# A change to a kernel

A Trainium2 kernel in Tile. Each change is traced through the code before it is run; then its result is given, and at the end why.

## The inputs

From the reference program:

~~~python
D_MODEL = 1024
BATCH = 1
SEQ = 512
DEPTH = 2
MEM_LEN = 256
HEAD_DIM = 64
N_SB_HEADS = 8
N_FOX_HEADS = 8
N_MEM_HEADS = 4
MEM_HEAD_DIM = 128
SB_W = N_SB_HEADS * HEAD_DIM
FOX_W = N_FOX_HEADS * HEAD_DIM
MEM_W = N_MEM_HEADS * MEM_HEAD_DIM
N_BRANCH = 3
IN_W = 3 * SB_W + 3 * FOX_W + N_FOX_HEADS + MEM_W
D_FF = ((8 * D_MODEL // 3 + 127) // 128) * 128
Q_BLOCK = 128
RMS_EPS = 1e-6
kernel_name = 'hybrid_sb_fox_mem_macaron'
_drawn_inputs = setup_inputs
def setup_inputs(seed: int = 0) -> dict:
    key = jax.random.key(seed)
    ks = jax.random.split(key, 32)
    L = DEPTH
    def w(k, shape, fan_in):
        return jax.random.normal(k, shape, jnp.float32) * (fan_in ** -0.5)
    def gain(k, shape):
        return 1.0 + 0.05 * jax.random.normal(k, shape, jnp.float32)
    return {
        'x': jax.random.normal(ks[0], (BATCH, SEQ, D_MODEL), jnp.float32),
        'mem': jax.random.normal(ks[1], (BATCH, MEM_LEN, D_MODEL), jnp.float32),
        'ffn1_pre_g': gain(ks[2], (L, D_MODEL)),
        'ffn1_post_g': gain(ks[3], (L, D_MODEL)),
        'ffn1_w_gate': w(ks[4], (L, D_MODEL, D_FF), D_MODEL),
        'ffn1_w_up': w(ks[5], (L, D_MODEL, D_FF), D_MODEL),
        'ffn1_w_down': w(ks[6], (L, D_FF, D_MODEL), D_FF),
        'mix_pre_g': gain(ks[7], (L, D_MODEL)),
        'mix_post_g': gain(ks[8], (L, D_MODEL)),
        'w_in': w(ks[9], (L, D_MODEL, IN_W), D_MODEL),
        'b_forget': 2.0 + 0.5 * jax.random.normal(ks[10], (L, N_FOX_HEADS), jnp.float32),
        'mem_norm_g': gain(ks[11], (D_MODEL,)),
        'w_mem_kv': w(ks[12], (L, D_MODEL, 2 * MEM_W), D_MODEL),
        'w_gate': w(ks[13], (L, D_MODEL, N_BRANCH * D_MODEL), D_MODEL),
        'b_gate': 0.02 * jax.random.normal(ks[14], (L, N_BRANCH * D_MODEL), jnp.float32),
        'w_br_sb': w(ks[15], (L, SB_W, D_MODEL), SB_W),
        'w_br_fox': w(ks[16], (L, FOX_W, D_MODEL), FOX_W),
        'w_br_mem': w(ks[17], (L, MEM_W, D_MODEL), MEM_W),
        'w_out': w(ks[18], (L, D_MODEL, D_MODEL), D_MODEL),
        'ffn2_pre_g': gain(ks[19], (L, D_MODEL)),
        'ffn2_post_g': gain(ks[20], (L, D_MODEL)),
        'ffn2_w_gate': w(ks[21], (L, D_MODEL, D_FF), D_MODEL),
        'ffn2_w_up': w(ks[22], (L, D_MODEL, D_FF), D_MODEL),
        'ffn2_w_down': w(ks[23], (L, D_FF, D_MODEL), D_FF),
    }
def setup_inputs(seed=0):
    import zlib
    import numpy as np
    out = dict(_drawn_inputs(seed))
    spreads = {}
    factors = {'mem_norm_g': 5.854, 'b_gate': 7.169}
    for name, (base, spread) in spreads.items():
        noise = np.random.default_rng([zlib.crc32(name.encode()), seed]).standard_normal(out[name].shape)
        drawn = base * np.exp(spread * noise) if base else spread * noise
        out[name] = __import__('jax').numpy.asarray(drawn.astype(out[name].dtype))
    for name, factor in factors.items():
        out[name] = (out[name] * factor).astype(out[name].dtype)
    return out
~~~

## The kernel

This version passes the check below. Parts that the changes do not touch are left out, as marked.

~~~python
import itertools
from contextlib import ExitStack, contextmanager
import concourse.bass as bass
import concourse.tile as tile
from concourse import mybir
from concourse.masks import make_identity
from concourse._compat import with_exitstack
F32 = mybir.dt.float32
F32R = mybir.dt.float32r
BF16 = mybir.dt.bfloat16
AF = mybir.ActivationFunctionType
ALU = mybir.AluOpType
AX = mybir.AxisListType
PSUM = bass.MemoryType.PSUM
P = 128
# ... lines 16 to 45 left out
):
    nc = tc.nc
    _, S, D = x.shape
    M = mem.shape[1]
    L = w_in.shape[0]
    NT = S // P
    ND = D // P
    MT = M // P
# ... lines 54 to 59 left out
    FC = 8
# ... lines 61 to 65 left out
    sb = ctx.enter_context(tc.tile_pool(name="sb", bufs=1))
    ps = ctx.enter_context(tc.tile_pool(name="ps", bufs=1, space=PSUM))
    nc.scalar.preload_act_table_set("natural_log_exp_and_others")
    ident = cst.tile([P, P], F32, name="ident")
    make_identity(nc, ident)
    ident16 = ident[:].bitcast(BF16)[:, 1::2]
    eps_t = cst.tile([P, 1], F32, name="eps_t")
    nc.vector.memset(eps_t[:], D * EPS)
    one_t = cst.tile([P, 1], F32, name="one_t")
    nc.vector.memset(one_t[:], 1.0)
    causal16 = cst.tile([P, P], BF16, name="causal16")
    begins16 = cst.tile([P, S], BF16, name="begins16")
# ... lines 78 to 84 stand in the diff
        return stile([P, 2, S], tag, name)
    def pbank(tag, name):
        return ps.tile([P, S], F32, tag=tag, bufs=4, name=name)
    gain_srcs = (ffn1_pre_g, ffn1_post_g, mix_pre_g, mix_post_g, ffn2_pre_g, ffn2_post_g)
    memg = cst.tile([P, ND], F32, name="memg")
    nbgate = cst.tile([P, L, 3 * ND], F32, name="nbgate")
    bfor = cst.tile([NH, L], F32, name="bfor")
    nbfor = cst.tile([NH, L], F32, name="nbfor")
    def vectors():
        vecs, n = tmp("vecs"), L * 3 * ND
        nc.gpsimd.dma_start(vecs[0:ND, 0:P], mem_norm_g.rearrange("(d p) -> d p", p=P))
        nc.gpsimd.dma_start(vecs[0:n, P:2 * P], b_gate.rearrange("l (d p) -> (l d) p", p=P))
        yield 0.0
        pt = pbank("z", "vecs_t")
        nc.tensor.transpose(pt[:, 0:ND], vecs[0:ND, 0:P], ident[0:ND, 0:ND])
        nc.tensor.transpose(pt[:, P:P + n], vecs[0:n, P:2 * P], ident[0:n, 0:n])
        nc.scalar.copy(memg[:], pt[:, 0:ND])
# ... lines 102 to 107 left out
    def more_constants():
        later = tc.keep_in_program_order
        t0 = tmp("c0")
# ... lines 111 to 121 left out
        for c in (0, 32, 64, 96):
            later(nc.vector.tensor_scalar(t1[c:c + 8, :8], ident[c:c + 8, c:c + 8], -1.0, None, ALU.mult))
# ... lines 124 to 126 left out
        nc.gpsimd.tensor_scalar(nbfor[:], bfor[:], -1.0, None, ALU.mult)
    @contextmanager
    def in_order(*engines):
# ... lines 130 to 133 left out
        at = next(k for k in reversed(range(len(traced))) if traced[k] is mark or traced[k].name == mark.name) + 1
        nosync = mybir.DependencyInfo(mybir.DependencyClass.NoSync, mybir.DependencyReason.DATA)
        for e in engines:
            prev = next((i for i in reversed(traced[:at]) if i.engine == e.engine), None)
            for i in traced[at:]:
                if i.engine == e.engine:
                    if prev is not None:
# ... lines 141 to 144 left out
    def split(h_ap, l_ap, src, scale=None, later=False):
        if scale is None:
            both = [nc.scalar.copy(h_ap, src)]
            make = lambda: nc.vector.tensor_tensor(l_ap, src, h_ap.bitcast(F32), ALU.subtract)
        else:
            both = [nc.scalar.activation(h_ap, src, AF.Copy, scale=scale)]
            make = lambda: nc.vector.scalar_tensor_tensor(l_ap, src, scale, h_ap.bitcast(F32), ALU.mult, ALU.subtract)
        if later:
            return make
        both.append(make())
        if Q.pinned:
            for ins in both:
                tc.keep_in_program_order(ins)
# ... lines 158 to 161 left out
    def sigmoid_neg(t, z, bias):
        log1p_exp(t, z, bias=bias)
        nc.vector.scalar_tensor_tensor(t, z, bias, t, ALU.add, ALU.max)
        nc.scalar.activation(t, t, AF.Exp, scale=-1.0)
    def mm3(pt, lh, ll, rh, rl, start, stop, free=False):
        nc.tensor.matmul(pt, lh, rh, start=start, stop=False, skip_group_check=free)
        nc.tensor.matmul(pt, lh, rl, start=False, stop=False, skip_group_check=free)
        nc.tensor.matmul(pt, ll, rh, start=False, stop=stop, skip_group_check=free)
    def gemm(pt, units, m, act, ks=None):
        last = sum(un.nk for un in units) - 1
        for un in units:
            for k in range(un.nk):
                kk = un.k0 + k
                if ks is not None and kk not in ks:
                    continue
                c = slice(m * P, (m + 1) * P)
                ah, al = act(kk)
                mm3(pt, un.h[:, k, c], un.l[:, k, c], ah, al, kk == 0, kk == last)
# ... lines 180 to 185 left out
    class Unit:
        def __init__(self, src, k0, nk, c0, ncol, name, scale=None):
            self.tags, self.place = ("wh", "wl"), "raw"
            self.src, self.k0, self.nk, self.c0, self.ncol, self.name, self.scale = src, k0, nk, c0, ncol, name, scale
            self.h = self.raw = None
        def waits(self):
            return self.raw is None and self.h is None
        def ring(self):
            return self.place == "raw"
        def fetch(self):
            if not self.waits():
                return
            Q.fetched += self.ring()
            self.raw = stile([P, self.nk, self.ncol], self.place, "raw_" + self.name, F32)
            nc.sync.dma_start(self.raw[:], self.src[self.k0 * P:(self.k0 + self.nk) * P, self.c0:self.c0 + self.ncol]
                              .rearrange("(k p) c -> p k c", p=P))
        def load(self):
            if self.h is not None:
                return
            self.fetch()
            self.split_from(self.raw[:])
            self.loaded()
        def loaded(self):
            self.raw = None
            if self.ring():
                Q.fetched -= 1
            Q.fetch_ahead()
        def split_from(self, raw, **how):
            shape = [P, self.nk, self.ncol]
            if isinstance(self.tags, str):
                both = stile([P, 2] + shape[1:], self.tags, "w_" + self.name)
                self.h, self.l = both[:, 0], both[:, 1]
            else:
                self.h = stile(shape, self.tags[0], "wh_" + self.name)[:]
                self.l = stile(shape, self.tags[1], "wl_" + self.name)[:]
            return split(self.h, self.l, raw, scale=self.scale, **how)
    class BlockUnit(Unit):
        BLOCKS = ((0, 0), (1, 0), (0, 0), None, None, (0, 1), (1, 0))
        def __init__(self, n, src, rows, k0, nk, ncol, keep, name, pair=None):
            super().__init__(src, k0, nk, 0, ncol, name)
            self.n, self.rows, self.keep, self.fetched = n, rows, keep, False
            self.pair = pair
        def waits(self):
            return not self.fetched
        def ring(self):
            return self.BLOCKS[self.n] is not None
        def block(self, dst, b):
            r = (b[0] * self.rows + self.k0) * P
            src, c = (self.src, b[1] * self.ncol) if self.pair is None else (self.pair[b[1]], self.c0)
            return nc.sync.dma_start(dst, src[r:r + self.nk * P, c:c + self.ncol].rearrange("(k p) c -> p k c", p=P))
        def fetch(self):
            if self.fetched:
                return
            self.fetched = True
            if self.n == 2:
                tc.keep_in_program_order(self.block(self.keep.get(0, self.k0), (0, 1)))
            if self.n == 3:
                tc.keep_in_program_order(self.block(self.keep.get(1, self.k0), (1, 1)))
            if self.ring():
                Q.fetched += 1
                self.raw = stile([P, self.nk, self.ncol], "raw", "raw_" + self.name, F32)
                self.block(self.raw[:], self.BLOCKS[self.n])
        def load(self):
            if self.h is not None:
                return
            self.fetch()
            t = self.keep.get(0, self.k0) if self.n >= 2 else None
            b = self.keep.get(1, self.k0) if self.n >= 3 else None
            if self.n < 2:
                src = self.raw[:]
            elif self.n == 2:
                nc.vector.tensor_tensor(t, t, self.raw[:], ALU.subtract)
                src = t
            elif self.n == 3:
                nc.vector.tensor_tensor(t, b, t, ALU.subtract)
                src = t
            elif self.n == 4:
                src = b
            elif self.n == 5:
                nc.vector.tensor_tensor(b, b, self.raw[:], ALU.subtract)
                src = b
            else:
                ins = (t, self.raw[:]) if self.pair is None else (self.raw[:], t)
                nc.vector.tensor_tensor(t, *ins, ALU.subtract)
                src = t
            self.split_from(src)
# ... lines 272 to 277 stand in the diff
            self.make, self.got = make, {}
        def get(self, *key):
            if key not in self.got:
                self.got[key] = self.make(*key)
            return self.got[key]
    def wpair(src, ktiles, c0, name, scale=None):
        return [Unit(src, k, min(4, ktiles - k), c0, 256, f"{name}_{k}", scale) for k in range(0, ktiles, 4)]
    class Queue:
        AHEAD = 4
        def __init__(self):
            self.jobs, self.at, self.gen, self.hold = [], 0, None, False
            self.chains, self.t = [], 0.0
            self.fetched = 0
            self.pinned = False
            self.since = 0.0
        def add(self, units, run, ready=None):
            self.jobs.append((units, run, ready))
            return len(self.jobs)
        def step(self, limit):
            while True:
                if self.gen is None:
# ... lines 299 to 301 left out
                    if ready is not None and not ready():
                        return None
                    for un in units:
                        un.load()
# ... lines 306 to 314 left out
        def load_ahead(self, n=AHEAD):
            ahead, i = 0, self.at + 1
            while i < len(self.jobs) and ahead < n:
                for un in self.jobs[i][0]:
                    un.load()
# ... lines 320 to 322 left out
        def load_next(self, n):
            for units, _, _ in self.jobs[self.at + 1:]:
                for un in units:
                    if un.h is None:
                        if n == 0:
                            return
                        un.load()
                        n -= 1
        def fetch_ahead(self):
            for units, _, _ in self.jobs[self.at:]:
                for un in units:
                    if un.waits():
                        if un.ring() and self.fetched == BUFS["raw"]:
                            return
                        un.fetch()
        def until(self, n):
            while self.at < n and self.step(n) is not None:
                pass
        def past(self, n, us_, limit):
            self.until(n)
            while self.at == n and self.since < us_ and self.step(limit) is not None:
                pass
        def spawn(self, chain):
            self.chains.append([self.t, chain])
        def weave(self, chain, limit, must=0):
            self.chains, self.t = [], 0.0
            if chain is not None:
                self.spawn(chain)
            while self.chains or self.at < must:
                c = min(self.chains, key=lambda c: c[0]) if self.chains else None
                if c is not None and c[0] <= self.t:
                    kind, us_ = next(c[1], (None, 0.0))
                    if kind is None:
                        self.chains.remove(c)
                    elif kind == "pe":
# ... lines 358 to 362 left out
                if dt is not None:
# ... lines 364 to 367 left out
    Q = Queue()
    hT = []
    hsave = nc.dram_tensor("hsave", (NT, P, D), F32, kind="Internal").ap()
    mn_saved = nc.dram_tensor("mn_saved", (2, P, ND, M), F32, kind="Internal").ap()
# ... lines 372 to 377 left out
    def rstd(st, a, b=None, pre=None):
        s, m, y, w = st[:, a:a + 1], st[:, 3:4], st[:, 4:5], st[:, 5:6]
        if pre is not None:
            nc.scalar.activation(y, s, AF.Ln, bias=st[:, pre:pre + 1])
            nc.vector.tensor_scalar(m, s, st[:, pre:pre + 1], None, ALU.add)
        elif b is None:
# ... lines 384 to 388 left out
        nc.scalar.activation(y, y, AF.Exp, scale=-0.5)
        nc.vector.scalar_tensor_tensor(w, m, y, y, ALU.mult, ALU.mult)
        nc.vector.scalar_tensor_tensor(y, w, -3.0, y, ALU.add, ALU.mult)
        return y
    class Sub:
        def __init__(self, name, g_post, g_pre, half, tag, slack=0.0):
            self.slack = slack
            self.name, self.g_post, self.g_pre, self.half, self.tag = name, g_post, g_pre, half, tag
            self.done, self.us = set(), []
# ... lines 398 to 401 left out
        def gains(self, quick=False):
            if quick:
                ones, rows = tmp("ones")[0:1, 0:P], [tmp(f"grow{hf}")[0:1] for hf in range(2)]
                nc.vector.memset(ones, 1.0)
                i, l = self.g_pre
                for row, c in zip(rows, HF):
                    nc.scalar.dma_start(row, gain_srcs[i][l:l + 1, c])
                self.gq = stile([P, D], self.tag, "gq" + self.name, F32)
                self.spread = [pbank("mm", f"gq{self.name}_{hf}") for hf in range(2)]
                for pt, row in zip(self.spread, rows):
                    tc.keep_in_program_order(nc.tensor.matmul(pt[:], ones, row, start=True, stop=True))
            if self.g_post is not None:
                self.gp = gain_row(*self.g_post, self.tag, "gp" + self.name)
            if self.g_pre is not None and not quick:
# ... lines 416 to 420 left out
        def scaled(self, dst, src, hf):
            c = RS * (0.5 if self.half else 1.0)
            nc.vector.scalar_tensor_tensor(dst, src, c, self.gp[:, HF[hf]], ALU.mult, ALU.mult)
# ... lines 424 to 430 left out
        def last_part(self, t, hf, c, pt, i):
# ... lines 432 to 434 left out
            nc.vector.scalar_tensor_tensor(fc, pt, RS * (0.5 if self.half else 1.0), self.gp[:, HF[hf]][:, c],
                                           ALU.mult, ALU.mult)
# ... lines 437 to 440 left out
            for hc in (HF[1 - hf], *(slice(HF[hf].start + p.start, HF[hf].start + p.stop) for p in HALVES)):
                nc.vector.scalar_tensor_tensor(h[:, hc], f[:, hc], r, h[:, hc], ALU.mult, ALU.add)
                nc.sync.dma_start(out[0, t * P:(t + 1) * P, hc], h[:, hc])
        def residual(self, t):
            r = rstd(self.sf[t], 0, 1)
            f, h = self.fs[t], hT[t]
            if self.g_pre is None:
                for c in HF:
                    nc.vector.scalar_tensor_tensor(h[:, c], f[:, c], r, h[:, c], ALU.mult, ALU.add)
                    nc.sync.dma_start(out[0, t * P:(t + 1) * P, c], h[:, c])
            else:
                nc.vector.scalar_tensor_tensor(h[:], f[:], r, h[:], ALU.mult, ALU.add)
                self.squared(h[:], self.sh[t], 0, f[:])
        def normed(self, t, parts=(FULL_D,)):
            r = rstd(self.sh[t], 0)
            for c in parts:
                nc.vector.scalar_tensor_tensor(self.fs[t][:, c], hT[t][:, c], r, self.gq[:, c], ALU.mult, ALU.mult)
        def turned(self, t):
            self.alloc()
            ts_ = slice(t * P, (t + 1) * P)
            for hf in range(2):
                pt = pbank("z", f"ut{self.name}_{t}_{hf}")
# ... lines 463 to 465 left out
                split(self.us[hf][:, :, 0, ts_], self.us[hf][:, :, 1, ts_],
                      pt[:].rearrange("p (e q) -> p e q", e=4), scale=RS)
            self.done.add(t)
        def chain(self, t):
            self.residual(t)
            if self.g_pre is not None:
                yield ("wait", W_H)
                self.normed(t)
                yield ("wait", W_U[t] + self.slack)
                self.turned(t)
                yield ("pe", 0.9)
    W_H, W_U = 4.8, (8.0, 7.0, 7.0, 5.7)
    TG = (0, 4, 8, 12)
# ... lines 479 to 485 stand in the diff
        act = lambda k, c=FULL: quad_act(src.us)(k, c)
        def silu(f, pg):
            s = tmp(f"s{name}_{f}")
            nc.scalar.activation(s[:], pg[:], AF.Silu)
            return s
        def hidden(f, pg, pu):
            s = silu(f, pg) if pg is not None else st.pop(("silu", f))
            nc.vector.tensor_tensor(s[:], pu[:], s[:], ALU.mult)
            t = blk("q" if f < EARLY + 2 else "o", f"hid{name}_{f}")
            hid[f] = t[:, 0], t[:, 1]
            split(*hid[f], s[:])
            if f == NF - 1:
                tc.keep_in_program_order(nc.scalar.preload_act_table_set("natural_log_exp_and_others"))
        def pair(f):
            i = f // 2
            if i not in hr:
                hr[i] = stile([P, 2, S], HR[i], f"hr{name}_{i}", F32)
            return hr[i]
        def whole(i, j):
            t = st["r", i, j] = stile([P, 4, S // 2], "f", f"r{name}_{i}{j}", F32)
            nc.vector.tensor_tensor(t[:], src.us[j][:, :, 0, HALVES[i]].bitcast(F32),
                                    src.us[j][:, :, 1, HALVES[i]].bitcast(F32), ALU.add)
        def block_sum(n, to, a, b, op, tag):
            r = st["r", to // 10, to % 10][:]
            nc.vector.tensor_tensor(r, *(st["r", x // 10, x % 10][:] for x in (a, b)), op)
            st["a", n] = r, tag
# ... lines 512 to 532 stand in the diff
        def input_block(n, k, e):
            c = slice(e * P, (e + 1) * P)
            if n in (0, 1, 6):
                i = n // 6
                t, c = src.us[(0, 1, None, None, None, None, 1)[n]], slice(i * S // 2 + c.start, i * S // 2 + c.stop)
                return t[:, k, 0, c], t[:, k, 1, c]
            t = st["ag", n]
            return t[:, 0, k, c], t[:, 1, k, c]
        def seeds(tag, name, parts):
            banks = [pbank(tag, f"{name}_{e}") for e in range(len(parts))]
# ... lines 543 to 579 stand in the diff
                u = st.pop(("hid", f, i))
                for b in range(2):
                    f2 = f + 2 * b
                    pt = pbank("mm" if f == TG[-1] else "z", f"th{name}_{f2}_{i}")
                    for m in range(2):
                        for e in range(2):
                            nc.tensor.transpose(pt[:, (2 * m + e) * P:(2 * m + e + 1) * P],
                                                u[:, e, (2 * b + m) * P:(2 * b + m + 1) * P], ident[:])
                    yield 0.45
# ... lines 589 to 603 stand in the diff
                for t in range(NT):
                    nc.sync.dma_start(hsave[t], hT[t][:])
        def halved(f, ug, uu, half):
            if half == 0:
                st["p"] = [pbank("mm", f"p{x}{name}_{f + m}") for x in "gu" for m in range(2)]
            else:
                Q.hold, Q.pinned = False, True
                Q.load_ahead()
                Q.pinned = False
                next(summed)
            c = HALVES[half]
            for uns, pts in ((ug, st["p"][:2]), (uu, st["p"][2:])):
                for low in (False, True):
                    for un in uns:
                        for k, (m, pt) in itertools.product(range(un.nk), enumerate(pts)):
                            kk, cols = un.k0 + k, slice(m * P, (m + 1) * P)
                            wh, wl = un.h[:, k, cols], un.l[:, k, cols]
                            ah, al = act(kk, c)
                            if low:
                                nc.tensor.matmul(pt[:, c], wh, al, start=False, stop=False, skip_group_check=True)
                                nc.tensor.matmul(pt[:, c], wl, ah, start=False, stop=kk == ND - 1, skip_group_check=True)
                            else:
                                nc.tensor.matmul(pt[:, c], wh, ah, start=kk == 0, stop=False, skip_group_check=True)
# ... lines 627 to 630 left out
        def gates(f, ug, ahead=False):
            st[f] = [pbank("mm", f"pg{name}_{f + m}") for m in range(2)]
# ... lines 633 to 636 left out
        def ups(f, uu):
            for m in range(2):
                pu = pbank("mm", f"pu{name}_{f + m}")
                yield from gemm(pu[:], uu, m, act)
                hidden(f + m, st[f][m], pu)
        def down_out(t, hf, pt, seeded):
            if seeded:
# ... lines 644 to 647 left out
        def first_factor(ci, n):
# ... lines 649 to 652 left out
            for b in range(2):
# ... lines 654 to 658 left out
                elif n == 3:
                    nc.vector.tensor_tensor(s, s, a(0, 0), ALU.subtract)
                elif n == 4:
                    nc.vector.tensor_tensor(s, a(0, 1), s, ALU.subtract)
                elif n == 5:
                    nc.vector.tensor_tensor(s, a(0, 0), a(1, 0), ALU.subtract)
                from_ = a(*((0, 0), (0, 1), None, None, None, None, (1, 1))[n]) if n in (0, 1, 6) else s
                split(h[:, two], l[:, two], from_, scale=-1.0 if n == 6 else None)
            st["a", ci, n] = h, l
        SUM = (0, 1, 2, 0, 2, 0, 0)
        TO = ((0, 0), (0, 0), (1, 1), (0, 1), (0, 1), (1, 1), (1, 0))
        def product(ci, n, uns):
            if n == 0 and ci == 0:
                dst.begin()
            if n < 6:
                first_factor(ci, ORDER[ORDER.index(n) + 1])
            if n in (0, 2):
                st["b", SUM[n]] = [pbank("z", f"pd{name}_{ci}_{n}_{e}") for e in range(2)]
            pts = st["b", SUM[n]]
            h, l = st["a", ci, n]
            opens, ends = n in (0, 2), n in (1, 4, 6)
            for un in uns:
                for k in range(un.nk):
                    kk = un.k0 + k
                    for e in range(2):
                        c = slice(e * P, (e + 1) * P)
                        mm3(pts[e][:], h[:, kk, c], l[:, kk, c], un.h[:, k], un.l[:, k], opens and kk == 0,
                            ends and kk == FC // 2 - 1, free=True)
                        yield 3 * S * PE_US
            i, hf = TO[n]
            for e in range(2):
                f = dst.fs[2 * i + e][:, HF[hf]]
                if n == 1 or ci == 0 and n in (0, 2, 3, 6):
                    nc.scalar.copy(f, pts[e][:])
                else:
                    nc.vector.tensor_tensor(f, f, pts[e][:], ALU.add)
            if n == 4:
                st["b", 1] = seeds("z", f"pd{name}_{ci}_1", [dst.fs[e][:, HF[0]] for e in range(2)])
        def products(ci):
            def make(i, k0):
                if k0 == 0:
                    st["bt", i] = stile([P, 2, 2, S], "k", f"bt{name}_{i}", F32)
                return st["bt", i][:, k0 // 2]
            keep, w = Keep(make), wd[l, ci * FC * P:(ci + 1) * FC * P]
            for n in ORDER:
                uns = [BlockUnit(n, w, FC // 2, k, 2, S, keep, f"d{name}_{ci}_{n}_{k}") for k in range(0, FC // 2, 2)]
                yield uns, (lambda n=n, uns=uns: product(ci, n, uns))
        marks, todo = {}, iter(())
        later = []
        def behind():
# ... lines 709 to 711 left out
        def some(n):
            for one in itertools.islice(todo, n):
                Q.add(*one)
        def turns(f):
            *jobs, turn = group(f)
            later.append(turn)
# ... lines 718 to 721 left out
        ug, uu = (wpair(w[l], ND, EARLY * P, f"{x}{name}_{EARLY}") for x, w in (("g", wg), ("u", wu)))
        marks["early"] = ug + uu
        for un, place in zip(ug + uu, ("tri", "tri", (spare, spare), (spare, spare))):
            un.tags = place
        summed = sums()
# ... lines 727 to 729 left out
        Q.add([], lambda: iter(park() or ()))
        marks["first"] = len(Q.jobs)
        pairs = [(wpair(wg[l], ND, f * P, f"g{name}_{f}"), wpair(wu[l], ND, f * P, f"u{name}_{f}")) for f in (18, 20)]
        add_sums()
        Q.add(pairs[0][0], lambda: gates(18, pairs[0][0], True))
        add_sums()
        todo = turns(TG[0])
        some(8)
        if name == "a0":
            Q.add([], vectors)
# ... lines 740 to 746 stand in the diff
            later[:] = over
        todo = downs(0)
        some(2)
        behind()
        some(1)
        Q.add(pairs[0][1], lambda: ups(18, pairs[0][1]))
        some(7)
        todo = downs(1)
        some(3)
        norm = aside() if aside is not None else None
        Q.add(pairs[1][0], lambda: gates(20, pairs[1][0]))
        some(4)
        if aside is not None:
            Q.add([], lambda: iter((next(norm),)))
        Q.add(pairs[1][1], lambda: ups(20, pairs[1][1]))
        if aside is not None:
            Q.add([], lambda: iter((next(norm),)))
        if aside is not None:
# ... lines 765 to 773 left out
    def down(w, ktiles, act, emit, name, dst, marks, before=None, carry=False):
# ... lines 775 to 777 left out
        def seed(hf, ts):
            for t, b in AFTER.get((ts[0], hf), ()) if carry else ():
                parts = HALVES if halves(b, t) else (FULL,)
                banks[t, b] = [pbank("mm", f"p{name}_{b}_{t}_{i}") for i in range(len(parts))]
                for pt, c in zip(banks[t, b], parts):
                    nc.scalar.copy(pt[:, c], dst.fs[t][:, HF[b]][:, c])
        def halves(hf, t):
            return t == NT - 1 and dst.g_pre is None and hf == 0
        def tiles(uns, hf, ts, done=None):
            seeded = (ts[0], hf) in banks
            pts = [banks.pop((t, hf))[0] if seeded else pbank("mm", f"p{name}_{hf}_{t}") for t in ts]
            for un in uns:
                for k in range(un.nk):
                    kk = un.k0 + k
                    for t, pt in zip(ts, pts):
                        ah, al = act(kk, slice(t * P, (t + 1) * P))
                        mm3(pt[:], ah, al, un.h[:, k], un.l[:, k], kk == 0 and not seeded, kk == ktiles - 1, seeded)
                        yield 3 * S * PE_US
                    if kk == 1:
                        seed(hf, ts)
                if done is not None:
                    done()
            for t, src in [(t, emit(t, hf, pt[:], seeded)) for t, pt in zip(ts, pts)]:
                dst.result(t, hf, src)
        def at_last(uns, hf, t):
            parts = [(c, pt) for c, pt in zip(HALVES, banks.pop((t, hf)))]
            for i, (c, pt) in enumerate(parts):
                for un in uns:
                    for k in range(un.nk):
                        kk = un.k0 + k
                        ah, al = act(kk, slice(t * P, (t + 1) * P))
                        mm3(pt[:, c], ah, al, un.h[:, k, c], un.l[:, k, c], False, kk == ktiles - 1, True)
                        yield 3 * S // 2 * PE_US
                dst.last_part(t, hf, c, pt[:, c], i)
        def late(uns, hf, t):
            if halves(hf, t):
                yield from at_last(uns, hf, t)
                return
            Q.hold = True
            ends = t == NT - 1 and not marks["next"][0]
            yield from tiles(uns, hf, (t,), (lambda: Q.load_next(1)) if ends else None)
            Q.spawn(dst.chain(t))
            if ends:
                Q.hold = False
        uns = [[Unit(w, k, 2, hf * S, S, f"{name}_{i}_{k}") for k in range(0, ktiles, 2)] for i, hf in enumerate((0, 1, 0))]
        def first():
            for un in uns[1] + marks["next"][0]:
                un.load()
            if before is not None:
                before()
            dst.gains()
            yield from tiles(uns[0], 0, PAIRS[0])
        def second():
            again = iter(uns[2])
            yield from tiles(uns[1], 1, PAIRS[1], lambda: next(again).load())
        Q.add(uns[0], first)
        marks["next"] = [], []
        marks["late"] = Q.add([], lambda: iter(()))
        for t in PAIRS[0]:
            Q.add(uns[1] if t == 0 else [], lambda t=t: late(uns[1], 1, t))
        Q.add(marks["next"][0], second)
        for t in PAIRS[1]:
            marks["end"] = Q.add(uns[2] if t == 2 else marks["next"][1], lambda t=t: late(uns[2], 0, t))
    mem_rstd = cst.tile([P, MT, 2], F32, name="mem_rstd")
    def mem_stats():
        for t in range(MT):
            raw, ss = stile([P, D], "v", f"mst{t}", F32), mem_rstd[:, t]
            nc.sync.dma_start(raw[:], mem[0, t * P:(t + 1) * P, :])
            nc.scalar.activation(raw[:], raw[:], AF.Square, accum_out=ss[:, 0:1])
            nc.vector.tensor_scalar(ss[:, 0:1], ss[:, 0:1], 1.0 / D, EPS, ALU.mult, ALU.add)
            nc.scalar.activation(ss[:, 1:2], ss[:, 0:1], AF.Ln)
            nc.scalar.activation(ss[:, 1:2], ss[:, 1:2], AF.Exp, scale=-0.5)
            nc.vector.tensor_scalar(ss[:, 0:1], ss[:, 0:1], ss[:, 1:2], None, ALU.mult)
            nc.vector.tensor_scalar(ss[:, 0:1], ss[:, 0:1], ss[:, 1:2], None, ALU.mult)
            nc.vector.tensor_scalar(ss[:, 0:1], ss[:, 0:1], -0.5, 1.5, ALU.mult, ALU.add)
            nc.vector.tensor_scalar(ss[:, 1:2], ss[:, 1:2], ss[:, 0:1], None, ALU.mult)
    def mem_norm(l, mn):
        mn[:] = [stile([P, ND, M], "tri", f"mn{l}_{i}") for i in range(2)]
# ... lines 856 to 862 left out
        for t in range(MT):
            raws.append(stile([P, D], "v", f"mraw{l}_{t}", F32))
            nc.sync.dma_start(raws[t][:], mem[0, t * P:(t + 1) * P, :])
        yield 0.0
        for t in range(MT):
            nc.vector.tensor_scalar(raws[t][:], raws[t][:], mem_rstd[:, t, 1:2], None, ALU.mult)
        yield 0.0
        for i in range(ND // 2):
            pt = pbank("z", f"mt{l}_{i}")
# ... lines 872 to 875 left out
            for j in range(2):
                d = 2 * i + j
                src = pt[:, j * M:(j + 1) * M]
                nc.scalar.activation(mn[0][:, d], src, AF.Copy, scale=memg[:, d:d + 1])
                nc.vector.scalar_tensor_tensor(mn[1][:, d], src, memg[:, d:d + 1],
                                               mn[0][:, d].bitcast(F32), ALU.mult, ALU.subtract)
# ... lines 882 to 885 left out
    def mem_kv(l, mn, ks, vs):
        mact = lambda k: (mn[0][:, k], mn[1][:, k])
        def keys(c, un):
            kt = stile([P, 2, 2, M], "v", f"mk{l}_{c}")
            pt = pbank("mm", f"pmk{l}_{c}")
            for m in range(2):
                for un1 in un:
                    for k in range(un1.nk):
                        kk, cols = un1.k0 + k, slice(m * P, (m + 1) * P)
                        ah, al = mact(kk)
                        mm3(pt[:, m * M:(m + 1) * M], un1.h[:, k, cols], un1.l[:, k, cols], ah, al, m == 0 and kk == 0,
                            m == 1 and kk == ND - 1, free=True)
                        yield 3 * M * PE_US
            split(kt[:, 0], kt[:, 1], pt[:].rearrange("p (e m) -> p e m", e=2))
            ks.append(kt)
        pvs = []
        def values(un):
            if un[0].k0 == 0:
                pvs.extend(pbank("mm", f"pmv{l}_{t}") for t in range(MT))
# ... lines 905 to 907 left out
            if un[0].k0 > 0:
                for t, pt in enumerate(pvs):
                    vs.append(stile([P, 2, S], "v", f"mv{l}_{t}"))
                    split(vs[t][:, 0], vs[t][:, 1], pt[:])
        for c in range(2):
            un = wpair(w_mem_kv[l], ND, c * 256, f"mk{l}_{c}")
            Q.add(un, lambda c=c, un=un: keys(c, un))
        un = [Unit(w_mem_kv[l], k, 2, S, S, f"mv{l}_{k}") for k in range(0, ND, 2)]
        Q.add(un[:2], lambda: values(un[:2]))
        return Q.add(un[2:], lambda: values(un[2:]))
    def vproj(un, act, t, pt):
        ts_ = slice(t * P, (t + 1) * P)
        for k in range(un.nk):
            kk = un.k0 + k
            ah, al = act(kk)
            mm3(pt[:, :un.ncol], ah[:, ts_], al[:, ts_], un.h[:, k], un.l[:, k], kk == 0, kk == ND - 1)
            yield 3 * un.ncol * PE_US
    def tri_tile(name):
        t = stile([P, 1 + 2 * TRIW // P, P], "tri", name)
# ... lines 927 to 933 left out
    def attend(pv, j, value, tri, ot, name):
        r, rl, _ = HEAD_ROWS[j]
        for kt in range(NT):
            lo = QLO[kt]
            v = value(kt)[:, 2 * j:2 * j + 2, :].rearrange("p e c -> p (e c)")
            for part in range(2):
                nc.tensor.matmul(pv[:, lo:], v, tri_part(tri, part, kt, kt * P - lo), start=(kt == 0 and part == 0),
# ... lines 941 to 944 left out
        split(ot[r, 0], ot[r, 1], s[r])
    def transposed(ptile, name):
        tri = tri_tile("pt" + name)
        for kt in range(NT):
            pt = pbank("z", f"pt{name}_{kt}")
            for i in range(kt, NT):
                nc.tensor.transpose(pt[:, i * P:(i + 1) * P], ptile[i][:, kt * P:(kt + 1) * P], ident[:])
            split(tri_part(tri, 0, kt), tri_part(tri, 1, kt), pt[:, kt * P:].rearrange("p (a b) -> p a b", b=P))
        return tri
    def stick_head(q, k, value, j, ot, name, late):
        banks = [[(i, 0)] for i in reversed(range(2, NT))] + [[(1, 0), (0, 2 * P)]]
        ptile = {}
        pzs = [pbank("z", f"z{name}_{rows[0][0]}") for rows in banks]
        for rows, pz in zip(banks, pzs):
            for n, (i, at) in enumerate(rows):
# ... lines 960 to 985 left out
        r, ro, _ = HEAD_ROWS[j]
        rs_ = slice(ro.start, min(ro.stop, 104))
        qk = stile([P, 2, S], "rs", "qk" + name)
# ... lines 989 to 993 left out
    def fox_head(q, k, value, j, qk, ot, name, ahead):
        rc = slice(0, 104 if j == 0 else P)
        ptile, stats = {}, sb.tile([P, NT, 2], F32, tag="st", bufs=2, name="st" + name)
# ... lines 997 to 1016 left out
        tri = transposed(ptile, name)
# ... lines 1018 to 1022 left out
    def mem_head(q, ks, vs, hd, ot, name, begun):
        scale = P ** -0.5
        pts = []
        for i2 in range(NT // 2):
            pz = pbank("z", f"z{name}_{i2}")
            for e in range(2):
                i = 2 * i2 + e
                qs = slice(i * P, (i + 1) * P)
                kk = ks[hd // 2]
# ... lines 1032 to 1049 left out
        tri = stile([P, 2, MT * S], "tri", "pt" + name)
# ... lines 1051 to 1073 left out
    def forget_cumsum(l, fl, holder):
        pt = pbank("mm", f"pfl{l}")
# ... lines 1076 to 1080 left out
        nc.scalar.activation(a, a, AF.Exp, scale=-1.0)
# ... lines 1082 to 1084 left out
        cs = stile([P, S], "cs", f"cs{l}")
# ... lines 1086 to 1091 left out
    def mixing(l, src, ks, vs, values, dst):
        act = lambda k, c=FULL: quad_act(src.us)(k, c)
        st, marks = {}, {}
# ... lines 1095 to 1102 left out
        def v_gates(br, c, un):
            st["fl"] = sb.tile([P, NT, NH], F32, tag="fl", bufs=1, name=f"fl{l}")
            for t in range(NT):
# ... lines 1106 to 1109 left out
                for un1 in un:
                    for k in range(un1.nk):
                        kk = un1.k0 + k
# ... lines 1113 to 1119 left out
        def v_half(br, c, un):
            for i in range(NT // 2):
# ... lines 1122 to 1124 left out
                for e in range(2):
                    for un1 in un:
                        for k in range(un1.nk):
                            kk = un1.k0 + k
# ... lines 1129 to 1225 left out
        for i, (br, _) in enumerate(heads):
# ... lines 1227 to 1312 left out
        for _ in range(n):
# ... lines 1314 to 1317 left out
        Q.hold = True
# ... lines 1319 to 1323 left out
        for un in ug[2:]:
            un.place = "v"
        for un in ug[:2]:
            un.fetch()
        nc.sync.dma_start(hT[2][:], x[0, 2 * P:3 * P, :])
        for un in ug[2:]:
# ... lines 1330 to 1413 left out
def kernel(**inputs):
# ... lines 1415 to 1419 left out
    for name in _INS:
        a = _np.ascontiguousarray(inputs[name])
        arrays[f"in_{name}_dram"] = a
        args.append(nc.dram_tensor(f"in_{name}_dram", a.shape, mybir.dt.from_np(a.dtype), kind="ExternalInput").ap())
    args.append(nc.dram_tensor("out_0_dram", (1, 512, 1024), F32, kind="ExternalOutput").ap())
# ... lines 1425 to 1428 left out
~~~

## The check

Each version is built for the chip and then run in the instruction-level simulator with its race detector on. The run must end, and the outputs must be finite and agree with the reference within bounds. A version can fail by a data race, a semaphore race, a deadlock, NaN or inf, wrong values, a read of memory that it has not written, or a refusal by the build. The simulator fills memory that was never written with NaN and refuses most reads of bytes that still belong to an earlier tile. Tile gives a tile its slot at its first write; tiles of one tag take their slots in the order in which the code first writes them, while other ready work may be reordered; a deadlock over slots is found when the kernel is built. The race detector takes semaphore waits and drains, with what follows from them, as order. Queue order serves between TensorE's matmuls and transposes, except in the row-tile case below; on another engine it does not order a compute instruction's write after an earlier compute instruction's read, whatever the distance. It also counts as data races, when nothing orders them, two engines on one PSUM bank and 32-partition quadrant, reads included; two matmuls from different row tiles of one tiling mode into one bank and quadrant; and two Pool instructions in which different Q7 cores both read or both write the same 16 partitions, the cores being counted from each operand's start partition. A wait on an engine's compute instruction covers its earlier compute instructions. Most reads of SBUF or PSUM bytes last written under another tensor's name are refused, padding included.

## Change 1, to the kernel above

~~~diff
--- before.py
+++ after.py
@@ -78,7 +78,7 @@
     sel = cst.tile([104, NH], F32, name="sel")
     def tmp(name):
         return sb.tile([P, S], F32, tag="f32t", bufs=5, name=name)
-    BUFS = {"u": 2, "v": 6, "q": 2, "k": 2, "o": 8, "tri": 2, "raw": 4, "rs": 1, "cs": 1, "wh": 4, "wl": 4, "f": 4}
+    BUFS = {"u": 2, "v": 6, "q": 2, "k": 2, "o": 8, "tri": 2, "raw": 4, "rs": 1, "cs": 1, "wh": 4, "wl": 4, "f": 5}
     def stile(shape, tag, name, dt=F32R):
         return sb.tile(shape, dt, tag=tag, bufs=BUFS[tag], name=name)
     def blk(tag, name):
@@ -272,6 +272,46 @@
             if self.ring():
                 self.raw = None
                 Q.fetched -= 1
+            Q.fetch_ahead()
+    class SumUnit(BlockUnit):
+        FIRST = {2: ((0, 1), (0, 0)), 4: ((1, 1),)}
+        THEN = {2: (1, 1), 3: (1, 0), 4: (0, 1)}
+        def __init__(self, n, src, rows, k0, nk, ncol, keep, name, pair, behind=None):
+            super().__init__(n, src, rows, k0, nk, ncol, keep, name, pair)
+            self.behind = behind
+        def waits(self):
+            return not self.fetched and (self.behind is None or self.behind.h is not None)
+        def ring(self):
+            return self.n < 2
+        def held(self):
+            return self.keep.get(int(self.n in (4, 5)), self.k0)
+        def plus(self, b):
+            r = (b[0] * self.rows + self.k0) * P
+            tc.keep_in_program_order(
+                nc.gpsimd.dma_start(self.held(), self.pair[b[1]][r:r + self.nk * P, self.c0:self.c0 + self.ncol]
+                                    .rearrange("(k p) c -> p k c", p=P), accum_op=ALU.add))
+        def fetch(self):
+            if self.fetched:
+                return
+            if self.ring():
+                super().fetch()
+                return
+            self.fetched = True
+            if self.n in self.FIRST:
+                first, *more = self.FIRST[self.n]
+                tc.keep_in_program_order(self.block(self.held(), first))
+                for b in more:
+                    self.plus(b)
+        def load(self):
+            if self.h is not None:
+                return
+            self.fetch()
+            self.split_from(self.raw[:] if self.ring() else self.held())
+            if self.ring():
+                self.raw = None
+                Q.fetched -= 1
+            elif self.n in self.THEN:
+                self.plus(self.THEN[self.n])
             Q.fetch_ahead()
     class Keep:
         def __init__(self, make):
@@ -479,7 +519,7 @@
     EARLY = NC * FC
     HR = ("o", "o", "o", "o", "o", "o", "tri", "tri")
     ORDER = (0, 2, 3, 4, 5, 1, 6)
-    FIRST = (0, 1, 2, 3, 4, 5, 6)
+    TURNS = (0, 2, 4, 1, 3, 5, 6)
     def ffn(l, src, wg, wu, wd, dst, name, spare, aside=None):
         hid, st = {}, {}
         hr = {}
@@ -512,21 +552,21 @@
         def parts_of(n):
             r, tag = st["a", n]
             t = stile([P, 2, 4, S // 2], tag, f"ag{name}_{n}")
-            split(t[:, 0], t[:, 1], r)
+            split(t[:, 0], t[:, 1], r, scale=-1.0 if n == 3 else None)
             st["ag", n] = t
         def sums():
             whole(1, 0)
             whole(1, 1)
-            block_sum(2, 11, 10, 11, ALU.add, "k")
+            block_sum(2, 11, 11, 10, ALU.subtract, "k")
             parts_of(2)
             yield
             whole(0, 0)
             block_sum(5, 10, 0, 10, ALU.subtract, "tri")
-            block_sum(3, 0, 11, 0, ALU.subtract, "k")
+            block_sum(3, 0, 11, 0, ALU.add, "k")
             parts_of(3)
             yield
             whole(0, 1)
-            block_sum(4, 1, 1, 0, ALU.subtract, "tri")
+            block_sum(4, 1, 0, 1, ALU.subtract, "tri")
             parts_of(4)
             parts_of(5)
             yield
@@ -543,37 +583,38 @@
             for pt, part in zip(banks, parts):
                 nc.scalar.copy(pt[:], part)
             return banks
-        def gate_up(f, n, uns, last_of_top):
-            seeded = ("gb", 1) in st if n == 1 else False
-            if n in (0, 1, 2) and not seeded:
-                st["gb", SUM[n]] = [pbank("mm", f"pt{name}_{f}_{n}_{e}") for e in range(2)]
-            pts = st.pop(("gb", 1)) if n == 1 else st["gb", SUM[n]]
-            opens, ends = n in (0, 1, 2), n in (1, 4, 6)
+        def gate_up(f, n, uns):
+            first = f == TG[0]
+            if n in (0, 2) or n == 1 and first:
+                st["gb", n] = [pbank("z" if n == 2 else "mm", f"pt{name}_{f}_{n}_{e}") for e in range(2)]
+            opens = n in (0, 2) or n == 1 and first
+            pts = st["gb", {1: 1, 2: 2, 4: 2}.get(n, 0)]
             for un in uns:
                 for k in range(un.nk):
                     kk = un.k0 + k
                     for e in range(2):
-                        mm3(pts[e][:], *input_block(n, kk, e), un.h[:, k], un.l[:, k], opens and kk == 0 and not seeded,
-                            ends and kk == ND // 2 - 1, free=True)
+                        mm3(pts[e][:], *input_block(n, kk, e), un.h[:, k], un.l[:, k], opens and kk == 0,
+                            n in (1, 4, 6) and kk == ND // 2 - 1, free=True)
                         yield 3 * S * PE_US
-            i, j = TO[n]
-            if n in (0, 2, 3, 6):
+            if n == 0 and not first:
+                st["gb", 1] = seeds("mm", f"pt{name}_{f}_1", [pt[:] for pt in pts])
+                return
+            i, j = {3: (0, 1)}.get(n, TO[n])
+            if n in (0, 2, 4, 6) or n == 1 and not first:
                 st["c", i, j] = stile([P, 2, S], "f", f"c{name}_{f}_{i}{j}", F32)
             t = st["c", i, j]
             for e in range(2):
-                if n == 6 or seeded:
+                if n in (1, 6) and not (n == 1 and first):
                     nc.scalar.activation(t[:, e], pts[e][:], AF.Silu)
-                elif n in (0, 2, 3):
+                elif n in (0, 2, 4):
                     nc.scalar.copy(t[:, e], pts[e][:])
                 else:
                     nc.vector.tensor_tensor(t[:, e], t[:, e], pts[e][:], ALU.add)
-            if n == 1 and not seeded:
+            if n == 1 and first:
                 nc.scalar.activation(t[:], t[:], AF.Silu)
-            if n == 4 and last_of_top == 1:
-                st["gb", 1] = seeds("mm", f"pt{name}_{f}_1", [st["c", 0, 0][:, e] for e in range(2)])
-            if n == 6 or n == last_of_top:
+            if n in (3, 6):
                 u = st["c", i, 1]
-                nc.vector.tensor_tensor(u[:], u[:], st["c", i, 0][:], ALU.mult)
+                nc.vector.scalar_tensor_tensor(u[:], u[:], -1.0, st["c", i, 0][:], ALU.mult, ALU.mult)
                 st["hid", f, i] = u
         def feature_major(f):
             for i in range(2):
@@ -589,15 +630,19 @@
                     out_ = pt[:].rearrange("p (m q) -> p m q", m=2)
                     nc.scalar.copy(pair(f2)[:, :, HALVES[i]], out_)
         def group(f):
-            order = FIRST if f == TG[0] else ORDER
-            top = max((1, 4), key=order.index)
             keep = Keep(lambda i, k0: stile([P, 2, S], "v", f"kt{name}_{f}_{i}_{k0}", F32)[:])
-            for n in order:
+            before, st["sums"] = st.get("sums"), {}
+            for n in TURNS:
                 uns = []
                 for k in range(0, ND // 2, 2):
-                    uns.append(BlockUnit(n, wg[l], ND // 2, k, 2, S, keep, f"t{name}_{f}_{n}_{k}", (wg[l], wu[l])))
-                    uns[-1].c0 = f * P
-                yield uns, (lambda n=n, uns=uns: gate_up(f, n, uns, top))
+                    behind = None
+                    if n in (2, 4):
+                        behind = st["sums"][n - 2, k] if before is None else before[n + 1, k]
+                    un = SumUnit(n, wg[l], ND // 2, k, 2, S, keep, f"t{name}_{f}_{n}_{k}", (wg[l], wu[l]), behind)
+                    un.c0 = f * P
+                    st["sums"][n, k] = un
+                    uns.append(un)
+                yield uns, (lambda n=n, uns=uns: gate_up(f, n, uns))
             yield [], lambda: feature_major(f)
         def park():
             if src.name != "x":
@@ -740,7 +785,7 @@
             Q.add([], lambda: iter(mem_stats() or ()))
         for g in TG[1:]:
             todo = turns(g)
-            some(2)
+            some(4)
             over, later[:] = later[1:], later[:1]
             behind()
             some(7)
~~~

### Trace

**Step 1. Hunks.**
- `BUFS["f"]` goes from 4 to 5: one more 4 KiB slot.
- `SumUnit` is new: weight sums are built in "v" tiles by Pool DMAs with `accum_op=ALU.add`.
- `TURNS` replaces `FIRST`.
- `sums`/`parts_of` change signs. Tags stay "k" and "tri".
- `gate_up` changes bank use ("mm", "z"), seeding, "f" tiles and the final sign.
- `group` builds `SumUnit`s with `behind` links.
- `some(2)` becomes `some(4)`: the previous group's `feature_major` comes two jobs later.

**Step 2. Weight sums.** With the pair, B00 and B10 are the halves of wg, and B01 and B11 those of wu.
- n=2: `FIRST[2]` writes B01 and adds B00. After the split, `THEN[2]` adds B11.
- n=3 splits B00+B01+B11, then adds B10.
- n=6 splits the sum of all four.
- n=4 holds B11 under key 1, then adds B01, so n=5 splits B01+B11.
- n=0 and n=1 load B00 and B10 through `super().fetch()`.

**Step 3. Activation sums.** `block_sum(2, 11, 11, 10, subtract)` gives D = A11-A10. Then r10 = A00-A10, computed before r00 changes. r00 becomes D+A00, and `scale=-1.0` negates it in the split. r01 = A00+D-A01. Inputs 0, 1 and 6 are A00, A01 and A11. The in-place sums are elementwise with identical patterns.

**Step 4. Do the products give the right blocks?** Let T = B00+B01+B11.
- c00 = M0+M1 = A00B00+A01B10.
- c01 = M2+M4 (n=4, bank 2) plus M0+M3 (n=3, bank 0) = A00B00 + D(B00+B01) - (A00+D)T + (A00+D-A01)B11 = -(A00B01+A01B11).
- c11 = M2 + (M0+M3+M5) = -(A10B01+A11B11).
- c10 = M0+M3+M5+M6 = A10B00+A11B10.

Both up blocks are negative. `scalar_tensor_tensor(u[:], u[:], -1.0, ..., ALU.mult, ALU.mult)` restores the sign. Silu acts only on c00 and c10, both positive. The signs close.

**Step 5. Tiles in `gate_up`.** First group: n=0 creates c00, n=2 creates c11, n=4 creates c01, and n=1 adds into c00 and applies Silu. n=3 is remapped to (0,1), adds and multiplies. n=5 adds into c11, and n=6 creates c10. Later groups: n=0 only seeds and returns, and n=1 creates c00 from the bank. Each read has an earlier writer.

**Step 6. Are the seeded banks' written-bits set?** ScalarE copies do not set them, per the Trainium skill's PSUM page. `halved` issues its second-half `start` on a bank whose first half is already written, which leaves the first half's bits clear. The first group avoids the seed: n=0 opens two "mm" banks with full 512-column matmuls, and n=1 opens the two others while n=0's stay live to n=6. All four "mm" banks therefore have full bits before group 4 seeds. Between groups nothing printed puts transposes in "mm": `feature_major` uses it only for `TG[-1]`, after the last gate seed. Closed.

**Step 7. Can banks deadlock?** "mm" needs two banks for n=0 and two for n=1, exactly 4. The previous group's are read out by its n=6. "z" needs two for n=2, released after n=4 is copied. `feature_major` of the previous group follows n=1, so it finds all "z" banks free. Reads of an open bank, and later matmuls into it, are on one tile, so Tile orders them.

**Step 8. "f" slots.** After group 0, u01 and u11 stay live. Group 4 before `behind()`: n=0 none, n=2 c11, n=4 c01, n=1 c00. That makes 5 live of 5. Then `feature_major(0)` frees two, n=3 frees c00 and n=6 takes one. Groups 8 and 12 repeat this. With 4 slots it would stick; with 5 it closes. The four r tiles of `sums` come before all of this and are dead.

**Step 9. "v" slots.** A group holds two key-0 and two key-1 tiles.
- Group 4's n=2 may fetch only once group 0's n=3 has `h`: 4+2 = 6 of 6.
- Group 4's key-1 tile waits until group 0's n=5 of the same k is split, and that split is the slot's last reader, already issued.
- Group 8's key-0 tiles wait for group 4's n=3, so at most 6 are live.
- `mem_stats` takes up to two "v" tiles after group 0's n=6. Group 4 then holds 4. Reaching group 8's keys would require loading group 4's n=3, a fifth job ahead, past what `AHEAD = 4` loads.
- Could `load()` fetch before its `behind` is loaded? Jobs load in queue order, and each `behind` is an earlier job.

Whether another tile sits in "v" through the groups depends on lines left out (`Sub.alloc`).

**Step 10. The accumulating DMAs.** They are issued on Pool, F32 to F32, DRAM to SBUF: the DMA page allows accumulation only from GpSimd. It also warns that an accumulate beside another access of the same bytes loses data. The plain write on sync and the `plus` touch one tile, so Tile makes the Pool DMA wait for the write's semaphore. Every later `plus` follows a `split_from` of that tile, whose ACT and DVE reads must complete first and had themselves waited for the earlier DMA. No two accumulates are adjacent. The destination names each element once. Descriptors are 2 KiB runs, small in number.

**Step 11. Lookup and ring count.** `st["sums"][0, k]` and `[2, k]` exist before n=2 and n=4 in `TURNS`. `before[3, k]` and `before[5, k]` exist because `*jobs, turn = group(f)` exhausts the generator. `Q.fetched` rises only in `super().fetch()` for n<2 and falls in `load` on the same condition. `fetch_ahead` skips units whose `waits()` is false.

**Step 12. Late tags.** ag4 and ag5 in "tri" are last read in group 12, before `feature_major(12)` writes hr 6 and 7 there. The later turn does not pass that point.

**Step 13. Space.** 4 KiB per partition is added. Tile shapes of several tags and of `hT` are in omitted lines, so the total cannot be formed.

**Step 14. Weighing.** Algebra, slots, written-bits and ordering all close. The riskiest new access is `plus` into a held tile, closed by its place after `split_from` on the same tile. What remains is SBUF space for the fifth "f" slot and an unseen tenant of "v". The forecast is a pass.

Verdict before the run: it passes the check (chance of passing: 77 in 100).

### Result

The version passed the check. It also gave the right result on a Trainium2 chip.

## Why change 1 passed

A near version deadlocked:

~~~text
DeadlockException: Deadlock detected!
Tile cs1_15218 (needed by I-15219, InstMemset from kernel.py::1126) is waiting for a slot of tag 'cs' of pool 'sb' (bufs=1); all of that tag's slots are held by cs0_5103.
Tile wh_ua0_16_0_210 (needed by I-212, InstTensorCopy from kernel.py::147) is waiting for a slot of tag 'v' of pool 'sb' (bufs=6); all of that tag's slots are held by kta0_0_0_0_192, kta0_0_0_2_195, kta0_0_1_0_198, kta0_0_1_2_200, raw_ua0_16_0_121, raw_ua0_16_4_123.
[cut]
~~~

From that version to this one (the hunks that bear on the fault; 2 others are left out):

~~~diff
--- before.py
+++ after.py
@@ -633,5 +636,7 @@
                 uns = []
                 for k in range(0, ND // 2, 2):
-                    behind = before[5, k] if before is not None and n == 4 else None
+                    behind = None
+                    if n in (2, 4):
+                        behind = st["sums"][n - 2, k] if before is None else before[n + 1, k]
                     un = SumUnit(n, wg[l], ND // 2, k, 2, S, keep, f"t{name}_{f}_{n}_{k}", (wg[l], wu[l]), behind)
                     un.c0 = f * P
~~~

The easiest place to break was the first feature group's early hold on tag "v". A `SumUnit` with n >= 2 has `ring()` false, so it is not counted in `Q.fetched`, and the `Q.fetched == BUFS["raw"]` stop in `fetch_ahead` holds it back only where an earlier ring unit ends the scan. It is fetched as soon as the scan reaches it and `waits()` allows, and its sum tile stays until its last split.

In the near version only n=4 of later groups had a `behind`. Group 0 therefore took all four sum tiles at once. The message lists them: `kta0_0_0_0_192`, `kta0_0_0_2_195`, `kta0_0_1_0_198`, `kta0_0_1_2_200`. With `raw_ua0_16_0_121` and `raw_ua0_16_4_123` they fill six of six. `wh_ua0_16_0_210` then needs a "v" slot. It is the split of a raw tile, which stays held until the split reads it. The sum tiles are held for products that come later.

This version sets `behind = st["sums"][n - 2, k] if before is None else before[n + 1, k]` for n in (2, 4). Group 0's n=2 tiles wait for n=0's split and its n=4 tiles for n=2's, so they come behind the early splits. Later groups take a key's new pair only after the old n=3 or n=5 split, which keeps the sums at six or fewer. That tag "v" deadlocked here with all its slots held comes from the message; why the tiles are held comes from the code. The `cs1` wait is likely downstream.

The trace in hindsight. Partly right reasons: step 9 found `behind` as the guard of "v", but counted only group 4 onward and `mem_stats`. It never tested group 0 against the early `ua0_16` raw tiles and their `wh` tiles, where the near version stuck; step 11 named `st["sums"][0, k]` only as a lookup. Step 8's "With 4 slots it would stick" is not run, since `feature_major` might be scheduled first. Step 9's "a fifth job ahead" rests on left-out lines of `load_ahead`: n=3 is sixth if the empty turn job counts. Steps 9 and 13 left "v" tenants and space open; the pass settles both for this build. The chip result also settles that the signs and seeds give right values there.

To carry over. When a change prefetches long-lived tiles outside a ring's count, check the first group too: count the tag's slots against tiles already waiting there to be split, and find the condition that delays the fetch.
